# Layer-0 convolution tail: rescheduling of the memory-key, layer-norm and output-projection work, and the range of output tiles that follows it

A Trainium2 kernel in Tile, reviewed for correctness before it was run.

## The reference

~~~python
import jax, jax.numpy as jnp
from jax import lax
import numpy as np
import math
D_MODEL = 1024
BATCH = 1
SEQ = 512
DEPTH = 2
N_A = DEPTH // 2
N_B = DEPTH - N_A
HEAD_DIM = 64
MEM_LEN = 256
N_MEM_HEADS = 4
MEM_WIDTH = N_MEM_HEADS * HEAD_DIM
MIX_WIDTH = D_MODEL - MEM_WIDTH
CONV_CH = MIX_WIDTH
CONV_WIDTH = 31
N_FOX_HEADS = MIX_WIDTH // HEAD_DIM
D_FF = 2816
FFN_CONV_WIDTH = 3
BLOCK_Q = 128
RMS_EPS = 1e-6
LN_EPS = 1e-5
def rmsnorm(x, g):
    xf = x.astype(jnp.float32)
    y = xf * lax.rsqrt(jnp.mean(xf * xf, axis=-1, keepdims=True) + RMS_EPS)
    return (y * g.astype(jnp.float32)).astype(x.dtype)
def layernorm(x, g, b):
    xf = x.astype(jnp.float32)
    mu = jnp.mean(xf, axis=-1, keepdims=True)
    var = jnp.mean(jnp.square(xf - mu), axis=-1, keepdims=True)
    y = (xf - mu) * lax.rsqrt(var + LN_EPS)
    return (y * g.astype(jnp.float32) + b.astype(jnp.float32)).astype(x.dtype)
def causal_dwconv(x, w, b):
    width, ch = w.shape
    y = lax.conv_general_dilated(
        x, w[:, None, :].astype(x.dtype), window_strides=(1,),
        padding=((width - 1, 0),), dimension_numbers=("NWC", "WIO", "NWC"),
        feature_group_count=ch)
    return y + b
def conformer_conv(u, b_glu, w_dw, b_dw, ln_g, ln_b):
    u = u + b_glu
    a, gate = jnp.split(u, 2, axis=-1)
    v = a * jax.nn.sigmoid(gate)
    v = causal_dwconv(v, w_dw, b_dw)
    v = layernorm(v, ln_g, ln_b)
    return jax.nn.silu(v)
def memory_attention(q, mem_k, mem_v):
    b, s, _ = q.shape
    qh = q.reshape(b, s, N_MEM_HEADS, HEAD_DIM)
    kh = mem_k.reshape(b, -1, N_MEM_HEADS, HEAD_DIM)
    vh = mem_v.reshape(b, -1, N_MEM_HEADS, HEAD_DIM)
    logits = jnp.einsum("bshd,bmhd->bhsm", qh, kh).astype(jnp.float32) * (HEAD_DIM ** -0.5)
    p = jax.nn.softmax(logits, axis=-1).astype(vh.dtype)
    o = jnp.einsum("bhsm,bmhd->bshd", p, vh)
    return o.reshape(b, s, MEM_WIDTH)
def forgetting_attention(q, k, v, cum_logf):
    b, s, h, dh = q.shape
    scale = dh ** -0.5
    outs = []
    for i in range(s // BLOCK_Q):
        q0 = i * BLOCK_Q
        kend = q0 + BLOCK_Q
        qb = q[:, q0:kend]
        kb = k[:, :kend]
        vb = v[:, :kend]
        logits = jnp.einsum("bqhd,bkhd->bhqk", qb, kb).astype(jnp.float32) * scale
        logits = logits + cum_logf[:, :, q0:kend, None] - cum_logf[:, :, None, :kend]
        qpos = q0 + jnp.arange(BLOCK_Q)
        kpos = jnp.arange(kend)
        logits = jnp.where(kpos[None, :] <= qpos[:, None], logits, -jnp.inf)
        p = jax.nn.softmax(logits, axis=-1).astype(vb.dtype)
        outs.append(jnp.einsum("bhqk,bkhd->bqhd", p, vb))
    return jnp.concatenate(outs, axis=1)
def conv_ffn(h, w_up, w_dw, b_dw, w_down):
    u = h @ w_up
    u = causal_dwconv(u, w_dw, b_dw)
    gate, val = jnp.split(u, 2, axis=-1)
    return (jax.nn.silu(gate) * val) @ w_down
def first_inputs(seed: int = 0) -> dict:
    key = jax.random.key(seed)
    ks = jax.random.split(key, 24)
    f32 = jnp.float32
    nrm = lambda k, shape, scale: jax.random.normal(k, shape, f32) * scale
    gain = lambda k, shape: 1.0 + 0.05 * jax.random.normal(k, shape, f32)
    d = D_MODEL
    return {
        "x": jax.random.normal(ks[0], (BATCH, SEQ, d), f32),
        "mem": jax.random.normal(ks[1], (BATCH, MEM_LEN, d), f32),
        "g_mix": gain(ks[2], (DEPTH, d)),
        "w_in_a": nrm(ks[3], (N_A, d, 2 * CONV_CH + MEM_WIDTH), d ** -0.5),
        "b_glu": nrm(ks[4], (N_A, 2 * CONV_CH), 0.02),
        "w_dw_a": nrm(ks[5], (N_A, CONV_WIDTH, CONV_CH), CONV_WIDTH ** -0.5),
        "b_dw_a": nrm(ks[6], (N_A, CONV_CH), 0.02),
        "ln_g": gain(ks[7], (N_A, CONV_CH)),
        "ln_b": nrm(ks[8], (N_A, CONV_CH), 0.02),
        "g_kv": gain(ks[9], (d,)),
        "w_kvf": nrm(ks[10], (d, 2 * MIX_WIDTH + N_FOX_HEADS), d ** -0.5),
        "b_f": 2.0 + 0.5 * jax.random.normal(ks[11], (N_FOX_HEADS,), f32),
        "w_in_b": nrm(ks[12], (N_B, d, MIX_WIDTH + MEM_WIDTH), d ** -0.5),
        "g_mem": gain(ks[13], (d,)),
        "w_mem_kv": nrm(ks[14], (DEPTH, d, 2 * MEM_WIDTH), d ** -0.5),
        "w_out": nrm(ks[15], (DEPTH, d, d), d ** -0.5),
        "g_ffn": gain(ks[16], (DEPTH, d)),
        "w_up": nrm(ks[17], (DEPTH, d, 2 * D_FF), d ** -0.5),
        "w_dw_f": nrm(ks[18], (DEPTH, FFN_CONV_WIDTH, 2 * D_FF), FFN_CONV_WIDTH ** -0.5),
        "b_dw_f": nrm(ks[19], (DEPTH, 2 * D_FF), 0.02),
        "w_down": nrm(ks[20], (DEPTH, D_FF, d), D_FF ** -0.5),
        "g_final": gain(ks[21], (d,)),
    }
def first_block(x, mem, g_mix, w_in_a, b_glu, w_dw_a, b_dw_a, ln_g, ln_b, g_kv, w_kvf, b_f,
              w_in_b, g_mem, w_mem_kv, w_out, g_ffn, w_up, w_dw_f, b_dw_f, w_down, g_final):
    bsz, seq, _ = x.shape
    mem_n = rmsnorm(mem, g_mem)
    k_sh = v_sh = cum_logf = None
    for l in range(DEPTH):
        h = rmsnorm(x, g_mix[l])
        mem_k, mem_v = jnp.split(mem_n @ w_mem_kv[l], 2, axis=-1)
        if l < N_A:
            p = h @ w_in_a[l]
            u, q_mem = p[..., :2 * CONV_CH], p[..., 2 * CONV_CH:]
            mix = conformer_conv(u, b_glu[l], w_dw_a[l], b_dw_a[l], ln_g[l], ln_b[l])
        else:
            if l == N_A:
                hk = rmsnorm(x, g_kv)
                kvf = hk @ w_kvf
                k_sh = kvf[..., :MIX_WIDTH].reshape(bsz, seq, N_FOX_HEADS, HEAD_DIM)
                v_sh = kvf[..., MIX_WIDTH:2 * MIX_WIDTH].reshape(bsz, seq, N_FOX_HEADS, HEAD_DIM)
                f_logit = (kvf[..., 2 * MIX_WIDTH:] + b_f).astype(jnp.float32)
                cum_logf = jnp.cumsum(jax.nn.log_sigmoid(f_logit), axis=1).transpose(0, 2, 1)
            p = h @ w_in_b[l - N_A]
            q, q_mem = p[..., :MIX_WIDTH], p[..., MIX_WIDTH:]
            q = q.reshape(bsz, seq, N_FOX_HEADS, HEAD_DIM)
            mix = forgetting_attention(q, k_sh, v_sh, cum_logf).reshape(bsz, seq, MIX_WIDTH)
        mem_o = memory_attention(q_mem, mem_k, mem_v)
        x = x + jnp.concatenate([mix, mem_o], axis=-1) @ w_out[l]
        x = x + conv_ffn(rmsnorm(x, g_ffn[l]), w_up[l], w_dw_f[l], b_dw_f[l], w_down[l])
    return rmsnorm(x, g_final)
GRID_W = 64
CHUNK = 128
Q_BLOCK = 128
D_A = D_MODEL // 2
H_A = 8
HD_A = D_A // H_A
D_B = D_MODEL // 2
H_B = D_B // HEAD_DIM
KV_HEADS = 2
Q_PER_KV = H_B // KV_HEADS
D_KV = KV_HEADS * HEAD_DIM
ROPE_AXIS_DIM = HEAD_DIM // 2
ROPE_THETA = 10000.0
EPS = 1e-6
SPLITS = (D_A, D_A, D_A, D_B, D_KV, D_KV, D_B)
D_IN = sum(SPLITS)
D_MIX = D_A + D_B
def rmsnorm_2(x, g):
    xf = x.astype(jnp.float32)
    y = xf * lax.rsqrt(jnp.mean(xf * xf, axis=-1, keepdims=True) + EPS)
    return (y * g.astype(jnp.float32)).astype(x.dtype)
def layernorm_2(x, g, b):
    xf = x.astype(jnp.float32)
    mu = jnp.mean(xf, axis=-1, keepdims=True)
    var = jnp.mean(jnp.square(xf - mu), axis=-1, keepdims=True)
    y = (xf - mu) * lax.rsqrt(var + EPS)
    return (y * g.astype(jnp.float32) + b.astype(jnp.float32)).astype(x.dtype)
def axial_rope_tables(seq_len):
    rows = seq_len // GRID_W
    row = jnp.broadcast_to(jnp.arange(rows, dtype=jnp.float32)[:, None], (rows, GRID_W)).reshape(-1)
    col = jnp.broadcast_to(jnp.arange(GRID_W, dtype=jnp.float32)[None, :], (rows, GRID_W)).reshape(-1)
    inv = ROPE_THETA ** (-jnp.arange(0, ROPE_AXIS_DIM, 2, dtype=jnp.float32) / ROPE_AXIS_DIM)
    ang_r = row[:, None] * inv[None, :]
    ang_c = col[:, None] * inv[None, :]
    return jnp.cos(ang_r), jnp.sin(ang_r), jnp.cos(ang_c), jnp.sin(ang_c)
def _rot_half(x, cos, sin):
    n = x.shape[-1] // 2
    c = cos[:, None, :].astype(x.dtype)
    s = sin[:, None, :].astype(x.dtype)
    x1, x2 = x[..., :n], x[..., n:]
    return jnp.concatenate([x1 * c - x2 * s, x2 * c + x1 * s], axis=-1)
def apply_axial_rope(x, tables):
    cr, sr, cc, sc = tables
    xr = _rot_half(x[..., :ROPE_AXIS_DIM], cr, sr)
    xc = _rot_half(x[..., ROPE_AXIS_DIM:], cc, sc)
    return jnp.concatenate([xr, xc], axis=-1)
def gmlp_group(u, v, ln_g, ln_b, ws, sb):
    b, s, _ = v.shape
    nc = s // CHUNK
    vn = layernorm_2(v, ln_g, ln_b).reshape(b, nc, CHUNK, H_A, HD_A)
    z = jnp.einsum('hij,bcjhd->bcihd', ws, vn) + sb.T[None, None, :, :, None]
    return u * z.reshape(b, s, D_A)
def gqa_axial_attention(q, k, v, qn_g, kn_g, tables):
    b, s, _ = q.shape
    q = rmsnorm_2(q.reshape(b, s, H_B, HEAD_DIM), qn_g)
    k = rmsnorm_2(k.reshape(b, s, KV_HEADS, HEAD_DIM), kn_g)
    v = v.reshape(b, s, KV_HEADS, HEAD_DIM)
    q = apply_axial_rope(q, tables)
    k = apply_axial_rope(k, tables)
    scale = HEAD_DIM ** -0.5
    nb = s // Q_BLOCK
    qb = q.reshape(b, nb, Q_BLOCK, KV_HEADS, Q_PER_KV, HEAD_DIM).transpose(1, 0, 2, 3, 4, 5)
    def attend(qblk):
        sc = jnp.einsum('bqkgd,bskd->bkgqs', qblk, k).astype(jnp.float32) * scale
        p = jax.nn.softmax(sc, axis=-1).astype(v.dtype)
        return jnp.einsum('bkgqs,bskd->bqkgd', p, v)
    o = lax.map(attend, qb)
    return o.transpose(1, 0, 2, 3, 4, 5).reshape(b, s, D_B)
def second_inputs(seed: int = 0) -> dict:
    key = jax.random.key(seed)
    ks = jax.random.split(key, 12)
    f32 = jnp.float32
    x = jax.random.normal(ks[0], (BATCH, SEQ, D_MODEL), f32)
    w_in = jax.random.normal(ks[1], (DEPTH, D_MODEL, D_IN), f32) * D_MODEL ** -0.5
    w_out = jax.random.normal(ks[2], (DEPTH, D_MIX, D_MODEL), f32) * D_MIX ** -0.5
    pre_g = 1.0 + 0.05 * jax.random.normal(ks[3], (DEPTH, D_MODEL), f32)
    post_g = 1.0 + 0.05 * jax.random.normal(ks[4], (DEPTH, D_MODEL), f32)
    ln_a_g = 1.0 + 0.05 * jax.random.normal(ks[5], (DEPTH, D_A), f32)
    ln_a_b = 0.02 * jax.random.normal(ks[6], (DEPTH, D_A), f32)
    spatial_w = jax.random.normal(ks[7], (DEPTH, H_A, CHUNK, CHUNK), f32) * CHUNK ** -0.5
    spatial_b = 1.0 + 0.05 * jax.random.normal(ks[8], (DEPTH, H_A, CHUNK), f32)
    q_norm_g = 1.0 + 0.05 * jax.random.normal(ks[9], (DEPTH, HEAD_DIM), f32)
    k_norm_g = 1.0 + 0.05 * jax.random.normal(ks[10], (DEPTH, HEAD_DIM), f32)
    return {"x": x, "w_in": w_in, "w_out": w_out, "pre_g": pre_g, "post_g": post_g,
            "ln_a_g": ln_a_g, "ln_a_b": ln_a_b, "spatial_w": spatial_w, "spatial_b": spatial_b,
            "q_norm_g": q_norm_g, "k_norm_g": k_norm_g}
def second_block(x, w_in, w_out, pre_g, post_g, ln_a_g, ln_a_b, spatial_w, spatial_b, q_norm_g, k_norm_g):
    seq_len = x.shape[1]
    tables = axial_rope_tables(seq_len)
    idx = list(np.cumsum(SPLITS)[:-1])
    for l in range(DEPTH):
        h = rmsnorm_2(x, pre_g[l])
        proj = jnp.einsum('bsd,de->bse', h, w_in[l])
        u_a, v_a, g_a, q, k, v, g_b = jnp.split(proj, idx, axis=-1)
        y_a = gmlp_group(u_a, v_a, ln_a_g[l], ln_a_b[l], spatial_w[l], spatial_b[l]) * jax.nn.silu(g_a)
        y_b = gqa_axial_attention(q, k, v, q_norm_g[l], k_norm_g[l], tables) * jax.nn.silu(g_b)
        y = jnp.concatenate([y_a, y_b], axis=-1)
        out = jnp.einsum('bse,ed->bsd', y, w_out[l])
        x = x + rmsnorm_2(out, post_g[l])
    return x
def setup_inputs(seed=0):
    out = dict(first_inputs(seed))
    for name, value in second_inputs(seed + 1).items():
        if name != "x":
            out[name + "_2"] = value
    return out
def reference(
    x, mem, g_mix, w_in_a, b_glu, w_dw_a, b_dw_a, ln_g, ln_b, g_kv, w_kvf, b_f, w_in_b, g_mem,
    w_mem_kv, w_out, g_ffn, w_up, w_dw_f, b_dw_f, w_down, g_final, w_in_2, w_out_2, pre_g_2,
    post_g_2, ln_a_g_2, ln_a_b_2, spatial_w_2, spatial_b_2, q_norm_g_2, k_norm_g_2,
):
    x = first_block(
        x, mem, g_mix, w_in_a, b_glu, w_dw_a, b_dw_a, ln_g, ln_b, g_kv, w_kvf, b_f, w_in_b,
        g_mem, w_mem_kv, w_out, g_ffn, w_up, w_dw_f, b_dw_f, w_down, g_final,
    )
    return second_block(
        x, w_in_2, w_out_2, pre_g_2, post_g_2, ln_a_g_2, ln_a_b_2, spatial_w_2, spatial_b_2,
        q_norm_g_2, k_norm_g_2,
    )
_drawn_inputs = setup_inputs
def setup_inputs(seed=0):
    import zlib
    import numpy as np
    out = dict(_drawn_inputs(seed))
    spreads = {}
    factors = {'ln_b': 2.724, 'g_mem': 6.029, 'ln_a_b_2': 3.948, 'q_norm_g_2': 8.0, 'k_norm_g_2': 8.0}
    for name, (base, spread) in spreads.items():
        noise = np.random.default_rng([zlib.crc32(name.encode()), seed]).standard_normal(out[name].shape)
        drawn = base * np.exp(spread * noise) if base else spread * noise
        out[name] = __import__('jax').numpy.asarray(drawn.astype(out[name].dtype))
    for name, factor in factors.items():
        out[name] = (out[name] * factor).astype(out[name].dtype)
    return out
~~~

## The kernel before

This version gave wrong values:

~~~text
output 0 (1, 512, 1024): relative error 1.063e+00 (under 2e-2 is asked for); farthest at (0, 480, 273): -5.666193962097168 for 3.847588539123535
~~~

Parts that the change does not touch are left out, as marked.

~~~python
from collections import deque
from contextlib import ExitStack
import concourse.bass as bass
import concourse.tile as tile
from concourse import mybir
from concourse._compat import with_exitstack
F32 = mybir.dt.float32
F32R = mybir.dt.float32r
I32 = mybir.dt.int32
AF = mybir.ActivationFunctionType
ALU = mybir.AluOpType
AX = mybir.AxisListType
ENG = mybir.EngineType
S = 512
D = 1024
KD = 8
MEM = 256
DFF = 2816
NP = DFF // 128
CH = 768
TAPS = 31
STEPS = 6
TAP0 = 4 * STEPS
NT = TAPS - TAP0
VW = S + 32
VAW = 256 + 12
RMS_EPS = 1e-6
LN_EPS = 1e-5
GROUPS = [list(range(0, 6)), list(range(6, 12)), list(range(12, 17)), list(range(17, 22))]
# ... lines 30 to 40 left out
def weight_plan():
# ... lines 42 to 49 left out
    add(*[f"cd.{i}" for i in range(6)], cols=128 * STEPS)
    add("mk1.0", "mk1.1", "o0.0", "o0.1", "mv1.0", "mv1.1")
    for l in range(2):
        if l == 1:
            add("qm1.0", "qm1.1")
            add(*[f"q.{t}" for t in range(6)])
            add("va.0", "va.1", cols=3 * VAW)
            add("va.2", cols=2 * VAW)
            add("vb.0", "vb.1")
            add(*[f"k.{t}" for t in range(6)])
            add("vc.0", "vc.1")
        add(*[f"o{l}.{m}" for m in range(0 if l else 2, 8)])
        for st in ffn_steps():
            if st[0] == "pair":
                add(f"ug{l}.{st[1]}", f"uv{l}.{st[1]}")
            else:
                add(f"dn{l}.{st[1]}.{st[2]}", cols=128 * len(GROUPS[st[1]]))
    for l in range(2):
        add(f"bk{l}")
        add(*[f"bq{l}.{t}" for t in range(4)])
        add(*[f"bw{l}.{c}" for c in range(4)])
        add(f"bv{l}", f"bh{l}.0", f"bh{l}.1", f"bh{l}.2", f"ws{l}", f"bh{l}.3")
        add(*[f"bu{l}.{t}" for t in range(4)])
        add(*[f"bg{l}.{t}" for t in range(4)])
        add(*[f"bo{l}.{m}" for m in range(8)])
    offs, at = {}, 0
    for name, cols in plan:
        offs[name] = (at, cols)
        at += 128 * cols
    return plan, offs, at
PLAN, OFFS, WTOTAL = weight_plan()
ORDER = [n for n, _ in PLAN]
PCOLS = [
    ("g_mix", 16), ("b_glu", 12), ("w_dw_a", 6 * NT), ("b_dw_a", 6), ("ln_g", 6), ("ln_b", 6),
    ("g_kv", 8), ("b_f", 1), ("fq", 3), ("fk", 3), ("g_mem", 8), ("g_ffn", 16), ("w_dw_f", 2 * 44 * 3), ("b_dw_f", 88),
    ("g_final", 8), ("pre_g", 16), ("post_g", 16), ("qn", 2), ("kn", 2), ("onehot", 12), ("sel", 2),
    ("lng2", 8), ("lnb2", 8),
]
POFF, _at = {}, 0
for _n, _w in PCOLS:
    POFF[_n] = (_at, _w)
    _at += _w
PTOTAL = _at
OPB = 34
YB = 16
FOXS = (3,)
WRAW = 3
WLO = 3
WHI = 4
THB = 4
GF = 2
WARM = 16
VB = 3
TAIL = (4, 1, 3)
@with_exitstack
def two_blocks_kernel(ctx: ExitStack, tc: tile.TileContext, xT, memT, wflat, params, ident_d, mask_d,
                      rope, sbrow, pgrow, out):
    nc = tc.nc
    V, A, G, T = nc.vector, nc.scalar, nc.gpsimd, nc.tensor
    gp = ctx.enter_context(tc.tile_pool(name="gp", bufs=1))
    pp = ctx.enter_context(tc.tile_pool(name="pp", bufs=1, space=bass.MemoryType.PSUM))
    def op(dt=F32R, n="op"):
        return gp.tile([128, 512], dt, tag="op", name=n, bufs=OPB)
    def ps(tag, bufs):
        return pp.tile([128, 512], F32, tag=tag, name=tag, bufs=bufs)
    def ps_mm():
        return ps("mm", 4)
    def ps_s():
        return ps("s", 2)
    def ps_t():
        return ps("t", 2)
    def small(shape, n, bufs=4):
        return gp.tile(shape, F32, tag=n, name=n, bufs=bufs)
    prm = gp.tile([128, PTOTAL], F32, name="prm")
    gmix = gp.tile([128, 16], F32, name="gmix")
    ident = gp.tile([128, 128], F32, name="ident")
    identr = gp.tile([128, 128], F32R, name="identr")
    maskr = gp.tile([128, 128], F32R, name="maskr")
    mraw = op(F32, "mraw")[:, :128]
    ones = gp.tile([128, 128], F32, name="ones")
    onesr = gp.tile([128, 128], F32R, name="onesr")
    gfp = gp.tile([128, 8], F32, name="gfp")
    qg8 = gp.tile([128, 2], F32, name="qg8")
    x = [gp.tile([128, S], F32, name=f"x{k}") for k in range(KD)]
    def P(name, i=0, w=1):
        if name == "g_mix":
            return gmix[:, i:i + w]
        o = POFF[name][0] + i
        return prm[:, o:o + w]
    def tt(o, a, b, f):
        V.tensor_tensor(out=o, in0=a, in1=b, op=f)
    def stt(o, a, s, b, f0, f1):
        V.scalar_tensor_tensor(out=o, in0=a, scalar=s, in1=b, op0=f0, op1=f1)
    def ts(o, a, s1, f0, s2=None, f1=None):
        if f1 is None:
            V.tensor_scalar(out=o, in0=a, scalar1=s1, scalar2=None, op0=f0)
        else:
            V.tensor_scalar(out=o, in0=a, scalar1=s1, scalar2=s2, op0=f0, op1=f1)
    def act(o, a, f, **k):
        A.activation(out=o, in_=a, func=f, **k)
    def f32(ap):
        return ap.bitcast(F32)
# ... lines 152 to 173 left out
    def drain():
        while back or delayed:
            tick()
    def run(gen, n=None):
        for _ in gen:
            tick()
            if n is not None:
# ... lines 181 to 183 left out
        return True
    def chain(gens):
        for g in gens:
            yield from g
    def split(src, hi, lo, n=0):
        A.copy(hi, src)
        if n:
            later(n, lambda: tt(lo, src, f32(hi), ALU.subtract))
        else:
            tt(lo, src, f32(hi), ALU.subtract)
    def split_scaled(src, s, hi, lo, n=0):
        act(hi, src, AF.Copy, scale=s)
        if n:
            later(n, lambda: stt(lo, src, s, f32(hi), ALU.mult, ALU.subtract))
        else:
            stt(lo, src, s, f32(hi), ALU.mult, ALU.subtract)
    wat = {"dma": 0, "split": 0}
    raws, parts = {}, {}
    def wdma_to(i):
        while wat["dma"] <= min(i, len(ORDER) - 1):
            n = wat["dma"]
            off, c = OFFS[ORDER[n]]
            raws[n] = gp.tile([128, 1024], F32, tag="wraw", name="wraw", bufs=WRAW)
            nc.sync.dma_start(out=raws[n][:, :c], in_=wflat[off:off + 128 * c].rearrange("(p c) -> p c", p=128))
            wat["dma"] += 1
    def wsplit_to(i):
        while wat["split"] <= min(i, len(ORDER) - 1):
            n = wat["split"]
            wdma_to(n)
            if ORDER[n][:2] in ("cd", "ws"):
                return
            c = OFFS[ORDER[n]][1]
            raw = raws.pop(n)
            hi = gp.tile([128, 1024], F32R, tag="whi", name="whi", bufs=WHI)
            lo = gp.tile([128, 1024], F32R, tag="wlo", name="wlo", bufs=WLO)
            split(raw[:, :c], hi[:, :c], lo[:, :c])
            parts[n] = hi, lo
            wat["split"] += 1
            wdma_to(n + 2)
    def raw_weights(name):
        i = ORDER.index(name)
        assert wat["split"] == i
        wdma_to(i + 2)
        wat["split"] += 1
        return raws.pop(i)
    def weights(name):
        i = ORDER.index(name)
        wsplit_to(i)
        return i, parts.pop(i)
    def mt(name, ops, evac, ks=None):
        i, (hi, lo) = weights(name)
        o = ps_mm()
        n = len(ops)
        w = ops[0][0].shape[-1]
        for e, k in enumerate(ks or range(n)):
            c = slice(k * 128, (k + 1) * 128)
            mm3(o[:, :w], hi[:, c], lo[:, c], ops[k][0], ops[k][1], e == 0, e == n - 1)
            if e == 1:
                wsplit_to(i + 2)
            yield
        evac(o)
    def mts(names, ops, evacs):
        ws = []
        for n in names:
            i, w = weights(n)
            ws.append(w)
        os = [ps_mm() for _ in names]
        for k in range(KD):
            c = slice(k * 128, (k + 1) * 128)
            for (hi, lo), o in zip(ws, os):
                mm3(o, hi[:, c], lo[:, c], ops[k][0], ops[k][1], k == 0, k == KD - 1)
            yield
        wsplit_to(i + 2)
        for e, o in zip(evacs, os):
            e(o)
    def token_major(names, ops, width, per, evac, ahead=2):
        nb = ops[0][0].shape[-1] // 128
        os = [ps_mm() for _ in range(nb)]
        for c, n in enumerate(names):
            i, (hi, lo) = weights(n)
            for kk in range(min(per, KD - c * per)):
                k = c * per + kk
                w = slice(kk * width, (kk + 1) * width)
                for t in range(nb):
                    b = slice(t * 128, (t + 1) * 128)
                    mm3(os[t][:, :width], ops[k][0][:, b], ops[k][1][:, b], hi[:, w], lo[:, w],
                        k == 0, k == KD - 1)
                    if kk == 0 and t == 1:
                        wsplit_to(i + ahead)
                    yield
        for t in range(nb):
            evac(t, os[t])
    def token_blocks(names, ops, width, per, evac):
        ws = []
        for n in names:
            i, w = weights(n)
            ws.append(w)
        for t in range(ops[0][0].shape[-1] // 128):
            o = ps_mm()
            b = slice(t * 128, (t + 1) * 128)
            for k in range(KD):
                hi, lo = ws[k // per]
                w = slice(k % per * width, (k % per + 1) * width)
                mm3(o[:, :width], ops[k][0][:, b], ops[k][1][:, b], hi[:, w], lo[:, w], k == 0, k == KD - 1)
                if k % 2:
                    yield
            if t == 2:
                wsplit_to(i + 1)
            evac(t, o)
    def colsum(srcs, rhs, w=1):
        nb = srcs[0].shape[-1] // 128
# ... lines 295 to 300 left out
    def rsqrt(o, v):
        n = v.shape[-1]
        i = gp.tile([128, 40], I32, tag="rsi", name="rsi", bufs=1)[:, :n]
        t = gp.tile([128, 40], F32, tag="rst", name="rst", bufs=1)[:, :n]
# ... lines 305 to 310 left out
    def spread_a(r, w=128):
        nb = r.shape[1]
        R = gp.tile([128, 4, 128], F32, tag="spread", name="spread", bufs=1)
        V.tensor_copy(R[:, :nb, :].rearrange("p b (g w) -> p b g w", w=w),
                      r.unsqueeze(3).to_broadcast([128, nb, 128 // w, w]))
        return R, nb
    def spread_b(Rn, dst):
        R, nb = Rn
        o = ps_t()
# ... lines 320 to 322 left out
    def rb_tile():
        return gp.tile([128, S], F32, tag="rb", name="rb", bufs=1)
    class Sq:
        def __init__(self, n=S, tag="ss"):
            self.ss = gp.tile([128, n], F32, tag=tag, name=tag, bufs=1)
            self.n = n
            self.first = True
        def add(self, src, n=0, **k):
            if self.first:
                act(self.ss, src, AF.Square, **k)
                self.first = False
                return
            q = gp.tile([128, S], F32, tag="sq", name="sq", bufs=2)[:, :self.n]
# ... lines 336 to 340 left out
    class Norm:
        def __init__(self, sq, d=D, eps=RMS_EPS):
            self.sq, self.d, self.eps = sq, d, eps
        def a(self):
# ... lines 345 to 349 left out
            rsqrt(self.r[:, :n], v[:, :n])
            self.R = spread_a(self.r[:, :n].unsqueeze(2))
        def b(self, dst=None):
            self.rb = rb_tile() if dst is None else dst
            spread_b(self.R, self.rb)
    def feed(k, gname, gi, sq=None, h=None, n=0):
        h = h or (op(), op())
# ... lines 357 to 365 left out
    HALVES = ((slice(0, 64), slice(64, 128)), (slice(64, 128), slice(0, 64)))
# ... lines 367 to 381 left out
    class Pair:
# ... lines 383 to 404 left out
        def exps(self, hh, i):
            nk = self.nks[i]
            p = self.wp.tile([128, nk], F32, tag=f"p{i}", name=f"p{i}", bufs=3)
            self.p[hh][i] = p
            c = 4 * hh + i
            act(p, self.s[:, :nk], AF.Exp, bias=self.nm, scale=self.scale(hh, i) if self.scale else 1.0,
                accum_out=self.sums[:, c:c + 1])
        def first(self, j):
            return next(i for i, nk in enumerate(self.nks) if nk > j * 128)
        def turn(self, hh, j):
            i0 = self.first(j)
            self.t[hh] = ps_t()
            for i in range(i0, 4):
                T.transpose(out=self.t[hh][:, (i - i0) * 128:(i - i0 + 1) * 128],
                            in_=self.p[hh][i][:, j * 128:(j + 1) * 128], identity=ident)
        def turn_out(self, hh, j):
            w = (4 - self.first(j)) * 128
            th = self.wp.tile([128, S], F32, tag="th", name="th", bufs=THB)[:, :w]
            if hh == 0:
# ... lines 424 to 427 left out
        def product(self, j):
            if j == 0:
                self.o = ps_mm()
            v = self.value(j)
            i0 = self.first(j) * 128
            for hh, (r, _) in enumerate(HALVES):
                mm(self.o[r, i0:], v[:, r], self.turned[hh], j == 0, j == self.nj - 1)
        def sums_a(self):
            ri = small([128, 8], "rinv", 2)
            V.reciprocal(out=ri, in_=self.sums)
            self.R = spread_a(ri.rearrange("p (h b) -> p b h", h=2), 64)
        def sums_b(self):
            self.rb = self.wp.tile([128, S], F32, tag="arb", name="arb", bufs=1)
            spread_b(self.R, self.rb)
        def finish(self):
            on = self.wp.tile([128, S], F32, tag="on", name="on", bufs=1)
            tt(on, self.o, self.rb, ALU.mult)
            self.sink(on)
    def attention(pairs, fill):
        for n in range(len(pairs) + 1):
# ... lines 448 to 451 left out
            for g in range(8):
# ... lines 453 to 475 left out
                if b and g == b.nj:
                    b.finish()
    def mem_attention(wp, qs, ks, vs, outs, qd_tile):
        pairs = []
        for t in range(2):
# ... lines 481 to 487 left out
            def prep(p=p, t=t):
                qd = [qd_tile() for _ in range(4)]
                stack_hi(qs[t], qd, True)
                stack_lo(qs[t], qd, True)
                p.terms = [[(qd[2 * hh + a], ks[t][:, hh * 256:(hh + 1) * 256]) for a in range(2)]
                           for hh in range(2)]
            p.prep = prep
# ... lines 495 to 497 left out
    wp0 = ln0.enter_context(tc.tile_pool(name="l0", bufs=1, reuse_waits="tile"))
    dp = ln0.enter_context(tc.tile_pool(name="dram", bufs=1, space=bass.MemoryType.DRAM))
    part = ExitStack()
    wp = part.enter_context(tc.tile_pool(name="l0a", bufs=1, reuse_waits="tile"))
# ... lines 502 to 521 left out
    m_norm = Norm(m_sq)
    mem_ops = []
    mrb = wp0.tile([128, MEM], F32, name="mrb")
    def mem_feed(c):
        hi, lo = op(), op()
        for a in range(2):
            cs = slice(a * MEM, (a + 1) * MEM)
            m_sq.add(mem_raw[c][:, cs])
            split_scaled(mem_raw[c][:, cs], P("g_mem", 2 * c + a), hi[:, cs], lo[:, cs])
            mem_ops.append((hi[:, cs], lo[:, cs]))
    vc = []
    vs = op(F32, "vs")
    parked = []
    raws4 = {}
    def load(i):
        raws4[i] = wp0.tile([128, 4, VW - 4], F32, tag="vr", name="vr", bufs=3)
# ... lines 538 to 569 left out
    def centre_a():
        mu = small([128, 4], "mu")
        ts(mu, centre["c"], 1.0 / 128, ALU.mult)
        centre["R"] = spread_a(mu.unsqueeze(2))
    def centre_b():
        centre["b"] = op(F32, "mub")
        spread_b(centre["R"], centre["b"])
    def centred(i):
        tt(vc[i], vc[i], centre["b"], ALU.subtract)
# ... lines 579 to 584 left out
    def gated(i, oa, og):
        v = wp0.tile([128, VW], F32, tag="v", name="v", bufs=VB)
        V.memset(v[:, :30], 0.0)
        V.memset(v[:, S + 30:], 0.0)
        g = wp0.tile([128, S], F32, tag="gg", name="gg", bufs=1)
# ... lines 590 to 593 left out
        d = dp.tile([128, VW], F32, tag="vd", name="vd", bufs=6)
# ... lines 595 to 600 left out
    with tc.manual_schedule():
# ... lines 602 to 607 left out
        h.append(feed(0, "g_mix", 0))
        wsplit_to(0)
        for k in range(1, 3):
            h.append(feed(k, "g_mix", 0))
        wsplit_to(1)
        ws = [weights(n)[1] for n in ("ga.0", "gg.0")]
        order = [(0, 0), (0, 1), (1, 0), (0, 2), (1, 1)]
# ... lines 615 to 617 left out
        for m, k in order + [(1, KD - 1)]:
            c = slice(k * 128, (k + 1) * 128)
            mm3(hold[m], ws[m][0][:, c], ws[m][1][:, c], h[k][0], h[k][1], k == 0, k == KD - 1)
            if (m, k) in ((0, 6), (0, 7)):
                wsplit_to(k - 4)
            if m == 0:
                if k + 3 < KD:
# ... lines 625 to 635 left out
        ts(qg8, P("qn", 0, 2), 0.125, ALU.mult)
        wsplit_to(3)
    pause = [lambda: None] * 5
    back.extend(pause[:4])
# ... lines 640 to 648 left out
    def gate(i):
        pair = []
        yield from mt(f"ga.{i}", h, pair.append)
        yield from mt(f"gg.{i}", h, pair.append)
        gated(i, *pair)
    with tc.manual_schedule():
# ... lines 655 to 658 left out
    def mem_key(l):
        def evac(o):
            kf = wp0.tile([128, MEM], F32, tag="mkf", name="mkf", bufs=2)
            tt(kf, o[:, :MEM], mrb, ALU.mult)
            kt = op()
            memk[l].append(kt)
            t = [kt[:, :MEM], kt[:, MEM:]]
            stack_hi(kf, t, False)
            later(1, lambda: stack_lo(kf, t, False))
        return evac
    def mem_value(l, ahead=2):
        def evac(t, o):
            cs = slice(t * 256, (t + 1) * 256)
            act(memv[l][:, cs], o[:, :256], AF.Copy, scale=m_norm.r[:, t:t + 1])
        return token_major([f"mv{l}.{c}" for c in range(2)], mem_ops, 256, 4, evac, ahead)
    def queries(to, alloc, nm):
        def evac(o):
            q = alloc()
            stt(q, o, 0.125, nm.rb, ALU.mult, ALU.mult)
            to.append(q)
        return evac
    qs = []
    to_q = queries(qs, lambda: wp0.tile([128, S], F32, tag="qm", name="qm", bufs=2), norm)
    for t in range(2):
        run(mt(f"mk0.{t}", mem_ops, mem_key(0)))
    run(mem_value(0))
    for t in range(2):
        run(mt(f"qm0.{t}", h, to_q))
    memo = [None, None]
    pairs = mem_attention(wp, qs, memk[0], memv[0], memo, lambda: op(n="qd"))
    pairs[0].prep()
    gates = chain([gate(i) for i in range(3, 6)])
    def fill(n, s):
        if n == 0 and s == 4:
            pairs[1].prep()
        run(gates, GF)
    attention(pairs, fill)
    run(gates)
    with tc.manual_schedule():
        for i in range(6):
            if 1 <= i < 4:
                load(i + 2)
            if i == 5:
                drain()
                first = ORDER.index("mk1.0")
                back.extend([lambda: wsplit_to(first), lambda: wsplit_to(first + 1)])
                act(small([128, 1], "ov"), ones[:, :1], AF.Silu)
            run(conv(i))
        moments(5)
        gen = chain([mt(f"mk1.{t}", mem_ops, mem_key(1)) for t in range(2)])
        run(gen, 8)
        c = colsum([vs, vq.ss], ones[:, 0:1])[:, :, :, 0]
        dm, var, r = (small([128, 4], n) for n in ("mu", "var", "rs4"))
        ts(dm, c[:, :, 0], 1.0 / CH, ALU.mult)
        ts(var, c[:, :, 1], 1.0 / CH, ALU.mult)
        R = spread_a(dm.unsqueeze(2))
        m2 = small([128, 4], "m2", 1)
        tt(m2, dm, dm, ALU.mult)
        tt(var, var, m2, ALU.subtract)
        ts(var, var, 0.0, ALU.max, LN_EPS, ALU.add)
        rsqrt(r, var)
        run(gen, TAIL[0])
        dmb = op(F32, "dmb")
        spread_b(R, dmb)
        R = spread_a(r.unsqueeze(2))
        run(gen)
        mixed = list(memo)
        hs, sq = [], Sq()
        done = residual(hs, sq, "g_ffn", 0)
        gen = mts(["o0.0", "o0.1"], mixed, [lambda o, m=m: done(m, o) for m in range(2)])
        run(gen, TAIL[1])
        lnb = rb_tile()
        spread_b(R, lnb)
        def normed(i):
            tt(vc[i], vc[i], dmb, ALU.subtract)
            stt(vc[i], vc[i], P("ln_g", i), lnb, ALU.mult, ALU.mult)
            act(vc[i], vc[i], AF.Silu, bias=P("ln_b", i))
            hl = op(), op()
            A.copy(hl[0], vc[i])
            mixed.append(hl)
        def normed_lo(i):
            hl = mixed[2 + i]
            tt(hl[1], vc[i], f32(hl[0]), ALU.subtract)
        normed(0)
        run(gen, 2 - TAIL[1])
        mem1 = mem_value(1, 0)
        for i in range(6):
            if i < 5:
                normed(i + 1)
            normed_lo(i)
            run(mem1, TAIL[2])
            run(gen, 1)
        run(mem1)
    run(gen)
    part.close()
    ln0.close()
    def ffn(l, h, sq, done):
        with tc.tile_pool(name=f"ffn{l}", bufs=1, reuse_waits="tile") as wp:
            norm = Norm(sq)
            ops = {}
            ys = {}
            def half(i, hf, o):
                wn = ("ug", "uv")[hf]
                w = POFF["w_dw_f"][0] + (l * 44 + hf * NP + i) * 3
                u = wp.tile([128, S], F32, tag=wn, name=wn, bufs=2)
                y = wp.tile([128, S], F32, tag="y" + wn, name="y" + wn, bufs=2)
                tt(u, o, norm.rb, ALU.mult)
                act(y, u, AF.Copy, scale=prm[:, w + 2:w + 3])
                ys[i, hf] = y
                def taps():
                    stt(y[:, 1:], u[:, :S - 1], prm[:, w + 1:w + 2], y[:, 1:], ALU.mult, ALU.add)
                    stt(y[:, 2:], u[:, :S - 2], prm[:, w:w + 1], y[:, 2:], ALU.mult, ALU.add)
                    if hf == 0:
                        act(y, y, AF.Silu, bias=P("b_dw_f", l * 44 + i))
                        return
                    stt(y, y, P("b_dw_f", l * 44 + NP + i), ys[i, 0], ALU.add, ALU.mult)
                    ops[i] = [wp.tile([128, S], F32R, tag="yop", name="yop", bufs=YB) for _ in range(2)]
                    split(y, ops[i][0], ops[i][1], 1)
                later(2, taps)
            for step in ffn_steps():
                if step[0] == "down":
                    g, m = step[1:]
                    last = g == len(GROUPS) - 1
                    if last and m == 0:
                        flush()
                    run(mt(f"dn{l}.{g}.{m}", [ops[i] for i in GROUPS[g]],
                           lambda o: done(m, o) if last else tt(x[m], x[m], o, ALU.add)))
                    continue
                i = step[1]
                gate = mt(f"ug{l}.{i}", h, lambda o: half(i, 0, o))
                val = mt(f"uv{l}.{i}", h, lambda o: half(i, 1, o))
                if i == 0:
                    hold = []
                    run(mt(f"ug{l}.{i}", h, hold.append))
                    flush()
                    norm.a()
                    run(val, 4)
                    norm.b()
                    half(i, 0, hold[0])
                else:
                    run(gate)
                run(val)
    for m in range(3, 8):
        run(mt(f"o0.{m}", mixed, lambda o: done(m, o)))
    h, sq1 = [], Sq()
    ffn(0, hs, sq, residual(h, sq1, "g_mix", 8))
    with tc.tile_pool(name="l1", bufs=1, reuse_waits="tile") as wp:
        norm = Norm(sq1)
        qs, hold = [], []
        to_q = queries(qs, lambda: wp.tile([128, S], F32, tag="qm", name="qm", bufs=2), norm)
        run(mt("qm1.0", h, hold.append))
        flush()
        norm.a()
        gen = mt("qm1.1", h, to_q)
        run(gen, 5)
        norm.b()
        to_q(hold[0])
        run(gen)
        Q = []
        to_Q = queries(Q, lambda: op(F32, "qf"), norm)
        def last_query():
            for k, _ in enumerate(mt("q.5", h, to_Q)):
                feed(k, "g_kv", 0, None, h[k], 1)
                yield
        qgen = chain([mt(f"q.{t}", h, to_Q) for t in range(5)] + [last_query()])
        def qd_tile():
            return wp.tile([128, S], F32R, tag="qd", name="qd", bufs=6)
        memo = [None, None]
        pairs = mem_attention(wp, qs, memk[1], memv[1], memo, qd_tile)
        pairs[0].prep()
        def fill(n, s):
            if n == 0 and s == 4:
                pairs[1].prep()
            run(qgen, 2)
        attention(pairs, fill)
        run(qgen)
        flush()
        y = wp.tile([128, S], F32, tag="th", name="fy", bufs=THB)
        e = wp.tile([128, S], F32, tag="th", name="fe", bufs=THB)
        u = wp.tile([128, S], F32, tag="th", name="fu", bufs=THB)
        cum = wp.tile([128, S], F32, tag="th", name="fc", bufs=THB)
        ch = wp.tile([128, S], F32R, tag="p3", name="ch", bufs=3)
        st = wp.tile([128, S], F32, name="st")
        kx = [wp.tile([128, S], F32R, name=f"kx{i}") for i in range(4)]
        fr = gp.tile([128, 4, 128], F32, tag="spread", name="spread", bufs=1)
        V.memset(fr, 0.0)
        def gates():
            o = ps_t()
            for b in range(4):
                T.transpose(out=o[:, b * 128:(b + 1) * 128], in_=fr[:, b, :], identity=ident)
            ts(y, o, P("b_f"), ALU.add)
# ... lines 850 to 870 left out
        def value(c):
            def evac(t, o):
                if t % 2 == 0:
                    val[c][t // 2] = op(F32, "val")
                cs = slice((t % 2) * 256, (t % 2) * 256 + 256)
                act(val[c][t // 2][:, cs], o[:, :256], AF.Copy, scale=norm.r[:, t:t + 1])
                if c == 0:
                    ts(fr[:, t, :].rearrange("p (g w) -> p g w", w=16)[:, :, :12],
                       o[:, 256:VAW].unsqueeze(1).to_broadcast([128, 8, 12]), norm.r[:, t:t + 1], ALU.mult)
            return evac
        run(token_major([f"va.{c}" for c in range(3)], h, VAW, 3, value(0)))
        later(2, gates)
# ... lines 883 to 886 left out
        K = []
        def key(o):
            kf = wp.tile([128, S], F32, tag="qm", name="kf", bufs=2)
            tt(kf, o, norm.rb, ALU.mult)
            K.append(kf)
        run(mt("k.0", h, key))
        run(mt("k.1", h, key))
        kgen = chain([mt(f"k.{t}", h, key) for t in range(2, 6)]
                     + [token_blocks([f"vc.{c}" for c in range(2)], h, 256, 4, value(2))])
        mixed = memo
        def fox(p):
# ... lines 898 to 904 left out
            def prep():
                ks = [wp.tile([128, S], F32R, tag="ks", name="ks", bufs=4) for _ in range(2)]
                kr = kx[2 * (p % 2):2 * (p % 2) + 2]
                stack_hi(K[p], ks, False)
                yield
                stack_lo(K[p], ks, False)
                for hh, (r, o) in enumerate(HALVES):
                    A.copy(kr[hh][r], f32(ks[hh][r]))
                yield
                yield
# ... lines 915 to 923 left out
                yield
                pair.terms = [[(qd[2 * hh], ks[hh]), (qd[2 * hh + 1], kr[hh])] for hh in range(2)]
            pair.prep = prep
            return pair
# ... lines 928 to 948 left out
    for m in range(2, 8):
        run(mt(f"o1.{m}", mixed, lambda o: done(m, o)))
    h, sq1, sq2 = [], Sq(), Sq(tag="ss2")
    def final(m, o):
# ... lines 953 to 959 left out
    class NormTwo:
        def a(self):
# ... lines 962 to 974 left out
            self.r, self.rf = r, rf
            self.R = spread_a(r.unsqueeze(2))
        def b(self):
            self.rb = rb_tile()
            spread_b(self.R, self.rb)
            self.R = spread_a(self.rf.unsqueeze(2))
        def c(self):
            self.rbf = wp.tile([128, S], F32, name="rbf")
            spread_b(self.R, self.rbf)
    for l in range(2):
        with tc.tile_pool(name=f"b{l}", bufs=1, reuse_waits="tile") as wp:
            def work(tag, bufs=1, dt=F32):
                return wp.tile([128, S], dt, tag=tag, name=tag, bufs=bufs)
            cos, sin = work("cos"), work("sin")
            sbt = wp.tile([128, 4, 128], F32, name="sbt")
# ... lines 990 to 1025 left out
            if l == 0:
                run(mt("bk0", h, key))
                flush()
                norm.a()
                for t in range(4):
                    run(mt(f"bq0.{t}", h, query))
                    if t == 0:
                        norm.b()
                    if t == 1:
                        norm.c()
            else:
                gen = mts([f"bk{l}", f"bq{l}.0", f"bq{l}.1"], h, [key, query, query])
                for k in range(KD + 1):
                    if k < KD:
                        update(k)
                    if k:
                        update_lo(k - 1)
                        next(gen)
                next(gen, None)
                norm.a()
                run(mt(f"bq{l}.2", h, query))
                norm.b()
                run(mt(f"bq{l}.3", h, query))
            fac = small([128, 4, 10], "fac", 1)
            fr = small([128, 4, 10], "fr", 1)
            def head_norms():
# ... lines 1052 to 1054 left out
                ts(fac, c.rearrange("p b s w -> p b (s w)"), 1.0 / 64, ALU.mult)
                tt(fac, fac, r2.unsqueeze(2).to_broadcast([128, 4, 10]), ALU.mult)
                ts(fac, fac, RMS_EPS, ALU.add)
                rsqrt(fr.rearrange("p b s -> p (b s)"), fac.rearrange("p b s -> p (b s)"))
                tt(fac, fr, norm.r.unsqueeze(2).to_broadcast([128, 4, 10]), ALU.mult)
            def key_scale():
                R = spread_a(fac[:, :, 0:2], 64)
                f = work("sw", 2)
                def s1():
                    spread_b(R, f)
                def s2():
                    tt(kraw[0], kraw[0], f, ALU.mult)
# ... lines 1067 to 1071 left out
            def gate_value(t, o):
                v = wp.tile([128, S], F32, tag=f"p{t}", name="va", bufs=3)
# ... lines 1074 to 1083 left out
            def gate_norm(t):
                ts(va[t], va[t], mv4[:, t, 0:1], ALU.subtract, rs4[:, t:t + 1], ALU.mult)
            gen = token_major([f"bw{l}.{c}" for c in range(4)], h, 512, 2, gate_value)
            run(gen, 3)
            head_norms()
            back.extend(key_scale())
            run(gen)
            back.append(gate_scale)
            back.extend([lambda t=t: gate_norm(t) for t in range(4)])
            vv = []
            def attn_value(o):
# ... lines 1095 to 1102 left out
                later(2, turn)
            run(mt(f"bv{l}", h, attn_value))
            gb = []
            def gate_b(o):
# ... lines 1107 to 1111 left out
            def spatial():
# ... lines 1113 to 1122 left out
                for t in range(4):
# ... lines 1124 to 1130 left out
                    stt(z[t].rearrange("p (c i) -> p c i", c=4), o.rearrange("p (c i) -> p c i", c=4),
                        P("lng2", 4 * l + t), sbt[:, t, :].unsqueeze(1).to_broadcast([128, 4, 128]),
                        ALU.mult, ALU.add)
                    yield
            for t in range(4):
                if t == 3:
                    while back:
                        tick()
                    run(spatial())
                run(mt(f"bh{l}.{t}", h, gate_b))
            drain()
            ya, yb = [None] * 4, [None] * 4
            ga = []
            def gate_u(t):
                def evac(o):
                    u = work("u")
                    tt(u, o, norm.rb, ALU.mult)
                    tt(z[t], z[t], u, ALU.mult)
                return evac
            def gate_a(t):
                def evac(o):
                    g = work(f"g{t}") if t > 1 else work(("cos", "sin")[t])
                    tt(g, o, norm.rb, ALU.mult)
                    ga.append(g)
                return evac
            def finish_a(t):
                act(ga[t], ga[t], AF.Silu)
# ... lines 1158 to 1161 left out
            for t in range(4):
# ... lines 1163 to 1172 left out
                pairs.append(p)
            jobs = chain([mt(f"bu{l}.{t}", h, gate_u(t)) for t in range(4)]
                         + [mt(f"bg{l}.{t}", h, gate_a(t)) for t in range(4)])
            if l == 0:
                for k in range(KD):
# ... lines 1178 to 1187 left out
            kin = [4, 5, 6, 0, 1, 2, 3, 7]
            ops = ya + yb
            if l == 0:
                sq, sq1 = Sq(), Sq()
                og, h = [], []
                def out_tile(m):
                    def evac(o):
                        g = op(F32, "og")
                        sq.add(o, 1)
                        act(g, o, AF.Copy, scale=P("post_g", m))
                        og.append(g)
                    return evac
                for m in range(8):
                    run(mt(f"bo0.{m}", ops, out_tile(m), kin))
                flush()
                post = Norm(sq)
# ... lines 1204 to 1227 left out
            def out_half(hf, t, o):
                c = 2 * t + hf
                j = gp.tile([128, S], F32, tag="sq", name="sq", bufs=2)
# ... lines 1231 to 1233 left out
            def out_rows(t):
# ... lines 1235 to 1238 left out
                for hf in range(2):
                    g = og[t][hf]
                    stt(g, g, r, xt[2 * t + hf], ALU.mult, ALU.add)
                    nc.sync.dma_start(out=out[t * 128:(t + 1) * 128, hf * 512:(hf + 1) * 512], in_=g)
            ops = [ops[k] for k in kin]
            run(token_major([f"bo1.{c}" for c in range(4)], ops, 512, 2, lambda t, o: out_half(0, t, o)))
            ws = []
            for c in range(4):
# ... lines 1247 to 1258 left out
            for t in range(4):
                b = slice(t * 128, (t + 1) * 128)
                o = ps_mm()
                for k in range(KD):
                    mm3(o, ops[k][0][:, b], ops[k][1][:, b], ws[k][0], ws[k][1], k == 0, k == KD - 1)
                out_half(1, t, o)
                out_rows(t)
def _layout(inputs):
# ... lines 1267 to 1348 left out
    p["b_f"] = np.tile(np.concatenate([a["b_f"], np.zeros(4, f)]), 8)[:, None]
    p["fq"] = np.tile(np.repeat(np.array([[1, 0, 0], [1, 0, 0], [0, 1, 0], [0, 0, 1]], f), 16, axis=0), (2, 1))
    p["fk"] = np.tile(np.repeat(np.array([[0, -1, 0], [0, 0, -1], [1, 0, 0], [1, 0, 0]], f), 16, axis=0), (2, 1))
# ... lines 1352 to 1374 left out
def kernel(**inputs):
# ... lines 1376 to 1382 left out
    for name, v in _layout(inputs).items():
        v = _np.ascontiguousarray(v)
        arrays[f"in_{name}_dram"] = v
        args.append(nc.dram_tensor(f"in_{name}_dram", v.shape, _mybir.dt.from_np(v.dtype), kind="ExternalInput").ap())
    args.append(nc.dram_tensor("out_0_dram", (S, D), _mybir.dt.float32, kind="ExternalOutput").ap())
# ... lines 1388 to 1392 left out
~~~

## The change

The tail of layer 0 interleaves the layer-1 memory-key projections, the channel layer norm of the convolution output and the first output projections, so that TensorE stays busy while VectorE and ScalarE compute the statistics. The key projections become their own generator `keys` with no weight look-ahead. The splits of the `o0.0` and `o0.1` weights are placed by hand, after the statistics chain. The broadcast of the reciprocal deviation moves ahead of the output projection, and the loop after the tail now covers output tiles 2 to 7.

~~~diff
--- before.py
+++ after.py
@@ -99,9 +99,9 @@
 THB = 4
 GF = 2
 WARM = 16
 VB = 3
-TAIL = (4, 1, 3)
+TAIL = (6, 8, 3)
 @with_exitstack
 def two_blocks_kernel(ctx: ExitStack, tc: tile.TileContext, xT, memT, wflat, params, ident_d, mask_d,
                       rope, sbrow, pgrow, out):
     nc = tc.nc
@@ -229,18 +229,18 @@
     def weights(name):
         i = ORDER.index(name)
         wsplit_to(i)
         return i, parts.pop(i)
-    def mt(name, ops, evac, ks=None):
+    def mt(name, ops, evac, ks=None, ahead=2):
         i, (hi, lo) = weights(name)
         o = ps_mm()
         n = len(ops)
         w = ops[0][0].shape[-1]
         for e, k in enumerate(ks or range(n)):
             c = slice(k * 128, (k + 1) * 128)
             mm3(o[:, :w], hi[:, c], lo[:, c], ops[k][0], ops[k][1], e == 0, e == n - 1)
             if e == 1:
-                wsplit_to(i + 2)
+                wsplit_to(i + ahead)
             yield
         evac(o)
     def mts(names, ops, evacs):
         ws = []
@@ -704,32 +704,32 @@
                 back.extend([lambda: wsplit_to(first), lambda: wsplit_to(first + 1)])
                 act(small([128, 1], "ov"), ones[:, :1], AF.Silu)
             run(conv(i))
         moments(5)
-        gen = chain([mt(f"mk1.{t}", mem_ops, mem_key(1)) for t in range(2)])
-        run(gen, 8)
+        keys = chain([mt(f"mk1.{t}", mem_ops, mem_key(1), None, 0) for t in range(2)])
+        run(keys, TAIL[0])
         c = colsum([vs, vq.ss], ones[:, 0:1])[:, :, :, 0]
         dm, var, r = (small([128, 4], n) for n in ("mu", "var", "rs4"))
         ts(dm, c[:, :, 0], 1.0 / CH, ALU.mult)
+        R = spread_a(dm.unsqueeze(2))
         ts(var, c[:, :, 1], 1.0 / CH, ALU.mult)
-        R = spread_a(dm.unsqueeze(2))
         m2 = small([128, 4], "m2", 1)
         tt(m2, dm, dm, ALU.mult)
         tt(var, var, m2, ALU.subtract)
         ts(var, var, 0.0, ALU.max, LN_EPS, ALU.add)
         rsqrt(r, var)
-        run(gen, TAIL[0])
+        run(keys, 8 - TAIL[0])
         dmb = op(F32, "dmb")
         spread_b(R, dmb)
         R = spread_a(r.unsqueeze(2))
-        run(gen)
+        wsplit_to(first + 2)
+        run(keys, TAIL[1])
+        lnb = rb_tile()
+        spread_b(R, lnb)
         mixed = list(memo)
         hs, sq = [], Sq()
         done = residual(hs, sq, "g_ffn", 0)
         gen = mts(["o0.0", "o0.1"], mixed, [lambda o, m=m: done(m, o) for m in range(2)])
-        run(gen, TAIL[1])
-        lnb = rb_tile()
-        spread_b(R, lnb)
         def normed(i):
             tt(vc[i], vc[i], dmb, ALU.subtract)
             stt(vc[i], vc[i], P("ln_g", i), lnb, ALU.mult, ALU.mult)
             act(vc[i], vc[i], AF.Silu, bias=P("ln_b", i))
@@ -739,9 +739,11 @@
         def normed_lo(i):
             hl = mixed[2 + i]
             tt(hl[1], vc[i], f32(hl[0]), ALU.subtract)
         normed(0)
-        run(gen, 2 - TAIL[1])
+        run(keys)
+        wsplit_to(first + 3)
+        run(gen, 2)
         mem1 = mem_value(1, 0)
         for i in range(6):
             if i < 5:
                 normed(i + 1)
@@ -797,9 +799,9 @@
                     half(i, 0, hold[0])
                 else:
                     run(gate)
                 run(val)
-    for m in range(3, 8):
+    for m in range(2, 8):
         run(mt(f"o0.{m}", mixed, lambda o: done(m, o)))
     h, sq1 = [], Sq()
     ffn(0, hs, sq, residual(h, sq1, "g_mix", 8))
     with tc.tile_pool(name="l1", bufs=1, reuse_waits="tile") as wp:
~~~

## The check

The check is the build for the chip, then a run in the instruction-level simulator with its race detector on. The run must end, and the outputs must be finite and agree with the reference within bounds. The ways it can end:

A. it passes
B. a data race: two accesses to the same memory (SBUF, PSUM or DRAM) that nothing orders, a PSUM bank conflict among them
C. a semaphore race: a wait that different increments can meet, or an increment or clear that is not ordered with a wait and can change what the wait sees
D. deadlock or hang: instructions wait on each other for ever, whether the build finds the cycle, the simulator stops, or the run times out
E. NaN or inf turns up in an output or on the way
F. wrong values: finite, but they differ from the reference by more than the check allows
G. a read of memory that was never written or still holds another tile's data, or an access out of bounds
H. the build refuses the kernel: no space, an operand or instruction that the hardware rules do not allow, or a check of the builder such as low-precision accumulation
I. the chip stops the program with an error

## The review, before the run

**Earlier failure.** The plan lists `o0.2` to `o0.7` after `mv1.1`, and the tail's `mts` computes only tiles 0 and 1. The old `range(3, 8)` therefore skipped `done(2, o)`. `x[2]` missed its residual, `hs` had seven entries, and `mt` paired `hs[2]`, built from tile 3, with weight block 2. That runs to the end and is grossly wrong, which fits an error near 1. `range(2, 8)` restores eight entries in order.

**Generator counts.** Each key `mt` yields 8 times and evacuates on the next resume.
- `run(keys, 6)` and `run(keys, 2)` finish the matmuls of `mk1.0`.
- `run(keys, 8)` evacuates `mk1.0` and issues all 8 steps of `mk1.1`.
- The final `run(keys)` evacuates `mk1.1`. Its delayed `stack_lo` gets its tick inside `run(gen, 2)`.

**Operands of the output projection.** `run(gen, 2)` uses `mixed[0]` and `mixed[1]`, which come from `memo`. Step k=2 runs in loop trip 0, after `normed(0)` and `normed_lo(0)`. Trip i issues k=i+2 after `normed_lo(i)`. Every low half is written before it is read.

**Weights.**
- With `ahead=0`, `wsplit_to(i + ahead)` does nothing.
- `wsplit_to(first + 2)` and `wsplit_to(first + 3)` then split `o0.0` and `o0.1` in plan order. `first` is set in trip i == 5.
- `wlo` has 3 slots: `mk1.0`, `mk1.1`, `o0.0`. `o0.1` reuses `mk1.0`, `mv1.0` reuses `mk1.1`, and `mv1.1` reuses `mv1.0`, whose matmuls are all issued by then.
- `whi` has 4 slots and is looser. `wraw` has 3, and each split frees one before the next load needs it.

**PSUM.** `mm` has 4 banks. The two key tiles are evacuated before `gen` takes two, and `mem1` takes the other two. `t` has 2 banks. If `colsum` takes one, its last read, `ts(var, c[:, :, 1], ...)`, precedes the `spread_b` for `lnb`. The total is 4+2+2 = 8 banks.

**Single-slot tiles.** `spread` holds `dm` until `spread_b(R, dmb)` is issued, and only then does `spread_a(r...)` ask for it. No visible code in the `keys` steps between the two calls another `spread_a`. `rb` was last the layer-0 norm broadcast, whose readers (queries and gates) are finished. Moving `spread_a(dm)` before the `var` instruction changes no dependence.

**The `op` pool, 34 slots.** Taking `vc` as `op` tiles, the tail peaks near 29: 8 for `mem_ops`, 4 for `memo`, 2 keys, `dmb`, 12 for the new pairs, and 2 remaining `vc`. The restored tile raises the later load to 16 for `mixed`, 14 for `hs`, 2 keys and perhaps one for `memv`, or 33. The last `hs` pair follows the final reads of `mixed`.

**Cycles.** Each value is produced earlier in program order than it is consumed, and each reused slot is freed by instructions already issued. Manual order in this section therefore closes no loop.

**Least trusted place.** `colsum([vs, vq.ss], ...)` now follows `moments(5)` by 6 ticks instead of 8. Any delayed accumulation must be issued within those ticks, or the variance misses a term. Visible delays are 1 or 2 ticks, and `drain()` ran before the last convolution. Six should suffice, though the body of `moments` is not shown.

**Numerics.** The arithmetic of the norm is unchanged, and the hi/lo split products remain for the sharp attention of the second block.

Chances: A 84%, B 2%, C 1%, D 4%, E 1%, F 6%, G 1%, H 1%, I 0%.

Forecast: A

## The result

The version passed the check.

## Why

**Output tile 2.** The tail computes tiles 0 and 1 through `gen = mts(["o0.0", "o0.1"], ...)`. The earlier loop then began at 3, so no printed line multiplied with `o0.2` or called `done(2, o)`. `mt` takes its length from `n = len(ops)`, so a short operand list is not refused. The earlier run ended with a relative error of 1.063. `for m in range(2, 8):` closes the gap. The other edits leave the arithmetic printed here the same, so this line is the evident reason for the change of result. A run with only this line changed was not run. The body of `residual` is left out, so the exact mispairing in the feed-forward block remains inferred.

**The single `spread` slot.** `spread_a` allocates with `bufs=1`. The order is `spread_a(dm...)`, `spread_b(R, dmb)`, `spread_a(r...)`, `spread_b(R, lnb)`, and nothing printed in the key steps between them takes the tag. Putting `R = spread_a(r.unsqueeze(2))` before `spread_b(R, dmb)` would rebind `R`, and `dmb` would receive the wrong statistic. With the first tile kept under another name for `spread_b`, the second tile would need a slot whose last reader stands later in the code. Under manual schedule that can close a cycle.

**`rb`.** `lnb = rb_tile()` now comes before the output projection. The slot's earlier holder is, as far as printed, the layer-0 broadcast, read by the queries and presumably by the gates, whose body is partly left out; both stand earlier. The later holder is the feed-forward norm, which comes after `normed(5)`.

**Key generator.** Six steps, then two, finish the matmuls of `mk1.0`. The next eight evacuate it and issue those of `mk1.1`. `run(keys)` before `run(gen, 2)` evacuates `mk1.1`, so `gen` and `mem1` find the four `mm` banks. Without it, `memk[1]` would lack its second tile.

**Operands of `gen`.** `mts` reads `ops[k]` from the growing list `mixed`. Two steps use the `memo` pairs, and trip i issues k = i + 2 after `normed_lo(i)`. A third step before the loop would index `mixed[2]` before the low half is written.

**Weight slots.** `wsplit_to(first + 2)` and `wsplit_to(first + 3)` keep plan order. A forgotten hand split would only move work, because `weights` calls `wsplit_to(i)` itself. While `o0.0` and `o0.1` are held, `mv1.1` must take the `wlo` slot that `mv1.0` left. The loop that does this is unchanged, and the earlier version ran to its end with it.

**`op` pool.** The restored tile adds, by inference, one pair to `hs`. The earlier run did not show that this fits in 34 slots, and the pass does. The exact peak is not printed.

**Statistics.** `colsum` now follows `moments(5)` by six ticks instead of eight. The pass shows that no needed term is missing beyond the tolerance. How many ticks `moments` needs is not settled, since its body is left out.

## On a chip

The printed result gives no timing, so whether the new order keeps TensorE busy on a chip is open. The Trainium skill, in "TensorE: Matmul & The Clock Gate", says that the TensorE clock falls back after idle gaps of about 3.4 µs, and avoiding such gaps is one benefit that the interleaving could bring. No run on a chip is shown.

## The review in hindsight

The forecast was right. The deciding step was comparing the tiles computed in the tail with the loop after it: "The old `range(3, 8)` therefore skipped `done(2, o)`." That explained the earlier error and left only the rescheduling to clear. The counts of generator steps, `mm` banks and `spread` order then narrowed the deadlock and wrong-value routes with lines of code.

One statement was firmer than the print allows. "`hs` had seven entries" depends on `residual`, whose body is left out. That did not change the result. "The last `hs` pair follows the final reads of `mixed`" has support in the print, because `mt` calls `evac(o)` after its last matmul and a delay can only move the pair later. The doubt over six ticks was rightly left open as the least trusted place.

## What to carry to other kernels

When work is split between a hand-interleaved section and a plain loop after it, list the indices each covers and check that together they cover every one exactly once. Code that takes its length from a list can run to the end with an entry missing and give only wrong values. When generators are rescheduled, count the steps at which each one evacuates, and check that every single-slot tile has its last reader in code before its next writer.
